# A change to a kernel

A Trainium2 kernel in raw Bass. Each change is traced through the code before it is run; then its result is given, and at the end why.

## The inputs

From the reference program:

~~~python
D_MODEL = 1024
BATCH = 1
SEQ = 512
DEPTH = 1
GRID_W = 64
D_MIX = D_MODEL
EPS = 1e-6
CONV_W = 256
CONV_K = 3
NA_HEADS = 4
NA_DH = 64
NA_W = NA_HEADS * NA_DH
NA_KH = 8
NA_KW = 16
GDN_HEADS = 4
GDN_DK = 128
GDN_DV = 128
GDN_W = GDN_HEADS * GDN_DV
GDN_CONV_K = 3
GDN_CHUNK = 64
GDN_QKV = 2 * GDN_HEADS * GDN_DK + GDN_W
IN_SPLITS = (CONV_W, CONV_W, CONV_W, NA_W, NA_W, NA_W, GDN_QKV, GDN_W, 2 * GDN_HEADS, 2 * GDN_HEADS)
D_IN = 3 * CONV_W + 3 * NA_W + GDN_QKV + GDN_W + 4 * GDN_HEADS
N_GROUPS = 4
EXPERTS_PER_GROUP = 8
N_EXPERTS = N_GROUPS * EXPERTS_PER_GROUP
TOP_K = 2
D_EXPERT = 512
MOE_BLOCK = 256
CHUNK = 64
GM_BLOCK = 128
GM_GROUP_DIM = 128
GM_WIDTH = D_MODEL
GM_GROUPS = GM_WIDTH // GM_GROUP_DIM
HG_DK = 128
HG_DV = 128
HG_HEADS = D_MODEL // 128
HG_KWIDTH = HG_HEADS * HG_DK
HG_WIDTH = HG_HEADS * HG_DV
HG_CHUNK = 16
D_FF = -((-8 * D_MODEL) // (3 * 256)) * 256
PLE_DIM = 256
ALPHA = (2.0 * DEPTH) ** 0.25
BETA = (8.0 * DEPTH) ** -0.25
def setup_inputs(seed=0):
    out = dict(first_inputs(seed))
    for name, value in second_inputs(seed + 1).items():
        if name != "x":
            out[name + "_2"] = value
    for name, value in third_inputs(seed + 2).items():
        if name != "x":
            out[name + "_3"] = value
    return out
def setup_inputs(seed=0):
    import zlib
    import numpy as np
    out = dict(_drawn_inputs(seed))
    spreads = {}
    factors = {'gdn_norm_w': 2.909,
     'router_group_b': 4.058,
     'router_expert_b': 3.47,
     'post_norm1_3': 8.0,
     'conv_b_3': 2.783,
     'conv_ln_g_3': 2.692,
     'conv_b_out_3': 2.743,
     'lambda_q1_3': 8.0,
     'lambda_k1_3': 6.316,
     'head_norm_3': 3.004,
     'pre_norm2_3': 2.756}
    for name, (base, spread) in spreads.items():
        noise = np.random.default_rng([zlib.crc32(name.encode()), seed]).standard_normal(out[name].shape)
        drawn = base * np.exp(spread * noise) if base else spread * noise
        out[name] = __import__('jax').numpy.asarray(drawn.astype(out[name].dtype))
    for name, factor in factors.items():
        out[name] = (out[name] * factor).astype(out[name].dtype)
    return out
~~~

## The kernel

This version passes the check below. Parts that the changes do not touch are left out, as marked.

~~~python
from contextlib import ExitStack
import concourse.bass as bass
from concourse import mybir
ALU = mybir.AluOpType
ACT = mybir.ActivationFunctionType
AX_X = mybir.AxisListType.X
F32 = mybir.dt.float32
R = mybir.dt.float32r
I32 = mybir.dt.int32
U32 = mybir.dt.uint32
P = 128
T = 512
TT = T // P
D = 1024
KD = D // P
# ... lines 16 to 18 left out
NA_H, NA_DH, GRID, NA_ROWS = 4, 64, 64, 8
# ... lines 20 to 108 left out
    def cols(c0, n, step=512):
# ... lines 110 to 180 left out
        g.also = None
        held[slot], slot = g, (slot + 1) % places
        g.first_tile = tile
        tile += g.tiles
        used += g.tiles == 0 and not g.apart
        g.release = ("tile_ready", tile) if g.tiles else ("partial_ready", used)
# ... lines 187 to 191 left out
def build(nc, w, out):
    L, order = plan(w)
    ctx = ExitStack()
    with ctx:
        sems = {}
        def sem(name):
            if name not in sems:
                sems[name] = ctx.enter_context(nc.semaphore(name))
            return sems[name]
        def signal(name):
            return sem(CHAIN_OF[name][0])
        def seen(name, value):
            chain, base = CHAIN_OF[name]
            return sem(chain), base + value
# ... lines 206 to 220 left out
        def parts(ap):
            for at, n, twin in twins[ap.tensor.name]:
                if at <= ap.offset < at + n:
                    return bass.AP(tensor=twin, offset=ap.offset - at, ap=[[n, P]] + [list(d) for d in ap.ap[1:]])
            raise ValueError("no parts there")
# ... lines 226 to 234 left out
        small = sb("small", [P, 384])
        bank = [ctx.enter_context(nc.psum_tensor(f"bank{i}", [P, 512], F32)) for i in range(8)]
# ... lines 237 to 239 left out
        def sq(name):
            return square[:, SQ[name], :]
# ... lines 242 to 248 left out
        eps = small[:, 0:1]
# ... lines 250 to 259 left out
            def step(ins):
                eng.wait_ge(sem(name), then(ins, name))
# ... lines 262 to 264 left out
        def bank_free(pe, tile):
            if tile >= 4:
                pe.wait_ge(sem("tile_read"), tile - 3)
# ... lines 268 to 280 left out
                    mm.then_inc(sem("tile_ready"), 1)
# ... lines 282 to 287 left out
                mm.then_inc(sem("tile_ready"), 1)
# ... lines 289 to 301 left out
                        mm.then_inc(sem("tile_ready"), 1)
# ... lines 303 to 305 left out
        class Slice:
# ... lines 307 to 310 left out
            def raw(self):
                t = ring_tile(self.g)
                return t[:, :, self.m * P:(self.m + 1) * P] if self.k0 is None else t[:, self.k0:self.k0 + 2, :]
# ... lines 314 to 327 left out
                    slices[-1].free = ("tile_ready", g.first_tile + m + 1)
# ... lines 329 to 341 left out
        def split_high(act, s, high, rhs=None, rhs_high=None):
# ... lines 343 to 349 left out
        def split_low(eng, s, high, rhs=None, rhs_high=None, rhs_low=None):
# ... lines 351 to 359 left out
        def project_begin(pe, slices, high, r_high, r_low, ready, first):
            for i, s in enumerate(slices):
                tile, w_high = s.g.first_tile + s.m, s.shaped(high(s.q % 2))
                pe.wait_ge(sem("split_low"), s.q + 1)
                bank_free(pe, tile)
                for k in range(s.g.kt):
                    if i == 0:
                        pe.wait_ge(*ready(k))
                    out = bank[tile % 4][:]
                    pe.matmul(out, parts(w_high[:, k, :]), parts(r_high(k)), start=(k == 0), stop=False)
                    pe.matmul(out, parts(s.raw()[:, k, :]), parts(r_high(k)), start=False, stop=False)
            for i, s in enumerate(slices):
                tile, w_high = s.g.first_tile + s.m, s.shaped(high(s.q % 2))
                for k in range(s.g.kt):
                    if i == 0:
                        first(k)
                    mm = pe.matmul(bank[tile % 4][:], parts(w_high[:, k, :]), parts(r_low(k)), start=False,
                                   stop=(k == s.g.kt - 1))
                mm.then_inc(sem("tile_ready"), 1)
        def project_split(pe, slices, high, r_high, r_low, first=None, between=None, behind=None, among=None):
            for i, s in enumerate(slices):
# ... lines 381 to 383 left out
                w_high = s.shaped(high(s.q % 2))
# ... lines 385 to 395 left out
                mm.then_inc(sem("tile_ready"), 1)
# ... lines 397 to 412 left out
                        mm.then_inc(sem("tile_ready"), 1)
                if not ends:
                    mm.then_inc(sem(s.free[0]), 1)
        def project_deep_split(pe, slices, high, r_high, r_low, start=True):
            for s in slices:
                g = s.g
                ends = g.tiles > 0 and s.k0 + 2 == g.kt
                pe.wait_ge(sem("split_low"), s.q + 1)
                for m in range(4):
                    if start:
                        bank_free(pe, g.first_tile + m)
                    c = slice(m * P, (m + 1) * P)
                    for k in range(2):
                        t = slice(k * T, (k + 1) * T)
                        mm = three_passes(pe, bank[(g.first_tile + m) % 4][:], s.shaped(high(s.q % 2))[:, k, c],
                                          s.raw()[:, k, c], r_high(s.q % 2)[:, t], r_low(s.q % 2)[:, t],
                                          start and k == 0, ends and k == 1)
                    if ends:
                        mm.then_inc(sem("tile_ready"), 1)
                if not ends:
                    mm.then_inc(sem(s.free[0]), 1)
                start = ends
# ... lines 435 to 438 left out
        def read_tile(eng, tile, first=False):
            eng.wait_ge(sem("tile_ready"), tile + 1)
            if first and tile:
                eng.wait_ge(sem("tile_read"), tile)
            return bank[tile % 4]
        def tiles_of(*gs):
            return [g.first_tile + m for g in gs for m in range(g.tiles)]
        def norm_at(n, what, v):
            shifted = [m for m in NORMS if m in SHIFTED]
            centered = [m for m in NORMS if m in CENTERED]
            rows_ = [m for m in NORMS if m != "n3"]
            among, per = {"squared": (NORMS, KD), "summed": (NORMS, KD), "std": (NORMS, 1), "rstd": (NORMS, 1),
                          "scaled": (rows_, KD), "out": (shifted, KD), "mean": (centered, 1),
                          "centered": (centered, KD)}[what]
            return sem(f"norm_{what}"), among.index(n) * per + v
        def keep_busy(pe, n, b):
            for _ in range(n):
                pe.matmul(bank[b][:], sq("ones"), square[:, 0:4, :].rearrange("p a n -> p (a n)"), start=True, stop=True)
# ... lines 457 to 460 left out
        def norm_sum(pe, n, k, squares):
            pe.wait_ge(*norm_at(n, "squared", k + 1))
            pe.matmul(bank[4][:], sq("mean"), squares(k % 2), start=(k == 0),
                      stop=(k == KD - 1)).then_inc(sem("norm_summed"), 1)
# ... lines 465 to 469 left out
        def norm_pe(pe, n, src, squares, ready=(), mean=True):
# ... lines 471 to 474 left out
        def norm_square(eng, n, k, src, squares):
            if k >= 2:
                eng.wait_ge(*norm_at(n, "summed", k - 1))
            if eng.engine == mybir.EngineType.Activation:
                ins = eng.activation(squares(k % 2), src, ACT.Square)
            else:
                ins = eng.tensor_tensor(squares(k % 2), src, src, ALU.mult)
            ins.then_inc(sem("norm_squared"), 1)
# ... lines 483 to 487 left out
        def norm_act(act, n, src, squares, rstd, e, shift=None, dst=None, ready=(), func=ACT.Identity,
                     high=None, between=None, each=None, squared=False, var=None, also=None, begin=None):
            for s, v in ready:
                act.wait_ge(s, v)
            act.preload_act_table_set("natural_log_exp_and_others")
            for k in range(KD) if not squared else ():
                if n in CENTERED:
                    act.wait_ge(*norm_at(n, "centered", k + 1))
                if each:
                    act.wait_ge(*each(k))
                norm_square(act, n, k, src(k), squares)
            if between:
                between()
            if var is not None:
                act.wait_ge(sem("norm_var"), 1)
            norm_root(act, n, rstd, e, var)
            if begin:
                begin()
            if n in SHIFTED:
                for k in range(KD):
                    act.wait_ge(*norm_at(n, "scaled", k + 1))
                    out = parts(high(k)) if high else dst(k)
                    act.activation(out, dst(k), func, bias=shift(k)).then_inc(sem("norm_out"), 1)
                    if also and k:
                        also(k - 1)
                if also:
                    also(KD - 1)
        def norm_dve(dve, n, src, rstd, gain, dst, xc=None, ready=(), between=None,
                     centre=None, last=None, also=None):
            for s, v in ready:
                dve.wait_ge(s, v)
            if n in CENTERED:
                dve.wait_ge(*norm_at(n, "mean", 1))
                for k in range(KD):
                    if centre:
                        ins = centre(k)
                    else:
                        ins = dve.tensor_tensor(xc(k), src(k), bank[5][:], ALU.subtract)
                    ins.then_inc(sem("norm_centered"), 1)
            if between:
                between()
            dve.wait_ge(*norm_at(n, "rstd", 1))
            if last:
                last()
            for k in range(KD):
                dve.scalar_tensor_tensor(dst(k), xc(k) if n in CENTERED else src(k), gain(k), rstd, ALU.mult,
                                         ALU.mult).then_inc(sem("norm_scaled"), 1)
                if also and k:
                    also(k - 1)
            if also:
                also(KD - 1)
        X = lambda k: x[:, k, :]
        Hn = lambda k: h[:, k, :]
        W = lambda i: A[:, i, :]
        nv = A[:, 10:12, :].rearrange("p a (b n) -> p (a b) n", b=2)
        bias = A[:, 36:44, :].rearrange("p a n -> p (a n)").rearrange("p (h n) -> p h n", h=NA_H)
# ... lines 544 to 547 left out
            act.dma_start(square[:, :, :], w["squares"]).then_inc(sem("squares_in"), 16)
# ... lines 549 to 575 left out
            mm.then_inc(sem("tile_ready"), 1)
# ... lines 577 to 580 left out
            dve.tensor_tensor(heads(t), heads(b[:]), spread(sq("ident"), 4), ALU.mult).then_inc(sem("tile_read"), 1)
            dve.wait_ge(sem("tile_read"), g.first_tile + 1)
            dve.tensor_reduce(mod_raw[:, j:j + 4], heads(t), AX_X, ALU.add).then_inc(signal("ada_summed_up"), 1)
        def ada_sum(dve, g, cond, step, ks=range(KD)):
# ... lines 585 to 599 left out
            dve.tensor_copy(mod_raw[:, j:j + 4], b[:, 0:4]).then_inc(sem("tile_read"), 1)
            dve.wait_ge(sem("tile_read"), g.first_tile + 1)
# ... lines 602 to 607 left out
            mm.then_inc(sem("tile_ready"), 1)
# ... lines 609 to 624 left out
            act.activation(mod_raw[:, j:j + 4], b[:, 0:4], ACT.Copy).then_inc(sem("tile_read"), 1)
# ... lines 626 to 630 left out
                dve.wait_ge(sem("tile_read"), g.first_tile + 1)
# ... lines 632 to 644 left out
        class ValueSlice(Slice):
            def raw(self):
                return ring_tile(self.g)[:, self.k0:self.k0 + 4, 256:512]
# ... lines 648 to 655 left out
            s.free = ("tile_ready", kv.first_tile + m + 1)
        for s in value_slices:
            s.free = ("tile_ready", kv.first_tile + kv.tiles)
# ... lines 659 to 686 left out
            mm.then_inc(sem("tile_ready"), 1)
            in_project(pe, kv_slices[:1])
            sum_apart_pe(pe, L["ada6"][0])
            pe.wait_ge(sem("tile_read"), g.first_tile + 1)
# ... lines 691 to 704 left out
                mm.then_inc(sem("tile_ready"), 1)
# ... lines 706 to 736 left out
                act.activation(W(12 + j), b[:], ACT.Copy).then_inc(sem("tile_read"), 1)
# ... lines 738 to 743 left out
            act.activation(ab_rows, b[0:16, :], ACT.Copy).then_inc(sem("tile_read"), 1)
            b = read_tile(act, kv.first_tile)
            act.activation(W(8), b[:], ACT.Copy).then_inc(sem("tile_read"), 1)
# ... lines 747 to 751 left out
            act.activation(W(9), b[:], ACT.Copy).then_inc(sem("tile_read"), 1)
# ... lines 753 to 755 left out
                act.activation(nv[:, t, :], b[:, 0:256], ACT.Copy).then_inc(sem("tile_read"), 1)
# ... lines 757 to 765 left out
                act.activation(W(dst), b[:], ACT.Copy).then_inc(sem("tile_read"), 1)
# ... lines 767 to 771 left out
                act.activation(W(24 + j), b[:], ACT.Silu).then_inc(sem("tile_read"), 1)
# ... lines 773 to 797 left out
                dve.wait_ge(sem("tile_read"), tile + 1)
# ... lines 799 to 816 left out
                dve.wait_ge(sem("tile_read"), L["cc_in"][0].first_tile + 4)
# ... lines 818 to 859 left out
            pe.wait_ge(sem("tile_read"), L["xq_in"][0].first_tile + 4)
            scores(0)
            pe.wait_ge(sem("tile_read"), L["z_in"][0].first_tile + 4)
# ... lines 863 to 979 left out
        def gdn_softplus_act(act):
            sp = tmp[:, 32:64]
# ... lines 982 to 1295 left out
        def scan_act(act):
            for i in range(GN):
                if i == 1:
                    act.wait_ge(*seen("scan_zero", 2))
                for g in range(2):
# ... lines 1301 to 1303 left out
                    for jj in range(2):
                        j = 2 * g + jj
                        ins = act.activation(v_new[:, j * P:(j + 1) * P], bank[g][:, (2 + jj) * P:(3 + jj) * P], ACT.Copy,
                                             scale=beta_step[:, i, j:j + 1])
# ... lines 1308 to 1361 left out
                act.wait_ge(sem("tile_read"), L["out"][0].first_tile + j + 1)
# ... lines 1363 to 1369 left out
                    .then_inc(sem("tile_read"), 1)
# ... lines 1371 to 1471 left out
        def route_dve(dve):
# ... lines 1473 to 1483 left out
            raw = bank[4][:, 0:144].rearrange("p (t n) -> p t n", t=TT)
# ... lines 1485 to 1620 left out
            sp.wait_ge(sem("tile_ready"), L["out"][-1].first_tile + 4)
# ... lines 1622 to 1735 left out
                dve.tensor_scalar(gain_mean(k), sq("mean"), col("final_norm_w", k), None, ALU.mult)
# ... lines 1737 to 1830 left out
        TMP = lambda i: W(44 + i)
# ... lines 1832 to 1849 left out
        def block1_pe(pe):
# ... lines 1851 to 1881 left out
        def block1_act(act):
            setup_act(act)
            norm_act(act, "n1", X, n1_sq, n1_r, eps, shift=lambda k: mod[:, k:k + 1], dst=Hn,
                     high=in_x_high, begin=lambda: in_begin_act(act), ready=((sem("x_in"), 16), seen("small_set", 1)))
# ... lines 1886 to 1907 left out
        def block1_dve(dve):
# ... lines 1909 to 1925 left out
            norm_dve(dve, "n1", X, n1_r, lambda k: mod[:, 8 + k:9 + k], Hn, between=modulation,
                     also=lambda k: in_low(dve, k))
# ... lines 1928 to 2035 left out
                    dve.tensor_tensor(v_tok(t)[:, c], b[:], row2(3)[:, c], ALU.add).then_inc(sem("tile_read"), 1)
# ... lines 2037 to 2062 left out
            dve.wait_ge(sem("tile_read"), L["u2"][-1].first_tile + 4)
# ... lines 2064 to 2077 left out
                dve.wait_ge(sem("tile_read"), tile + 1)
# ... lines 2079 to 2082 left out
            dve.wait_ge(sem("tile_ready"), L["ga2"][-1].first_tile + 4)
# ... lines 2084 to 2091 left out
                    act.wait_ge(sem("tile_read"), g.first_tile + t + 1)
# ... lines 2093 to 2107 left out
                act.activation(W(j), b[:], ACT.Copy).then_inc(sem("tile_read"), 1)
# ... lines 2109 to 2115 left out
                    .then_inc(sem("tile_read"), 1)
# ... lines 2117 to 2169 left out
                dve.wait_ge(sem("tile_read"), tile + 1)
# ... lines 2171 to 2182 left out
                    dve.tensor_tensor(i_tok(t)[:, c], b[:], bias_i[:, c], ALU.add).then_inc(sem("tile_read"), 1)
                for s in group[3:]:
                    split_low(dve, s, fqi_high)
            dve.wait_ge(sem("tile_ready"), L["i2"][-1].first_tile + 4)
# ... lines 2187 to 2189 left out
            dve.wait_ge(sem("tile_read"), L["i2"][-1].first_tile + 4)
# ... lines 2191 to 2199 left out
                    mm.then_inc(sem("tile_ready"), 1)
                between(i)
        def wo_mean(pe, k):
            pe.wait_ge(sem("tile_read"), L["wo2"][0].first_tile + k + 1)
# ... lines 2204 to 2266 left out
        def hg_dve(dve):
# ... lines 2268 to 2276 left out
            def differences(j):
                dve.wait_ge(*seen("hg_b", 2 * j + 2))
                for i, span in enumerate(SPANS):
                    half = span // 2
# ... lines 2281 to 2289 left out
            def products(j):
# ... lines 2291 to 2294 left out
                for i, span in enumerate(SPANS):
                    half = span // 2
# ... lines 2297 to 2347 left out
                dve.tensor_tensor(W(16 + j), W(16 + j), b[:], ALU.mult).then_inc(sem("tile_read"), 1)
                dve.wait_ge(sem("tile_read"), tile + 1)
# ... lines 2350 to 2357 left out
                dve.scalar_tensor_tensor(X(j), X(j), ALPHA, b[:], ALU.mult, ALU.add).then_inc(sem("tile_read"), 1)
        def hg_act(act):
            def exps_within(j):
                act.wait_ge(*seen("hg_b", 2 * j + 1))
                act.activation(hg_q0(j), hg_b16(j), ACT.Exp).then_inc(signal("hg_exp"), 1)
                act.activation(hg_k0(j), hg_b16(j), ACT.Exp, scale=-1.0).then_inc(signal("hg_exp"), 1)
                act.wait_ge(*seen("hg_b", 2 * j + 2))
                act.activation(hg_start(j), hg_b128(j), ACT.Exp).then_inc(signal("hg_exp"), 1)
                act.activation(decays[:, 4 * j:4 * j + 4], hg_b128(j).rearrange("p (a n) -> p a n", n=P)[:, :, P - 1],
                               ACT.Exp).then_inc(signal("hg_exp"), 1)
            def exps_between(j):
                act.wait_ge(*seen("hg_d", 2 * j + 1))
                act.activation(hg_levels(j), hg_levels(j), ACT.Exp).then_inc(signal("hg_exp"), 1)
                act.wait_ge(*seen("hg_d", 2 * j + 2))
                act.activation(hg_end(j), hg_end(j), ACT.Exp).then_inc(signal("hg_exp"), 1)
            def out_copy(j):
                act.wait_ge(*seen("hg_o", j + 1))
                act.activation(W(24 + j), bank[5][:], ACT.Copy).then_inc(signal("hg_out"), 1)
            exps_within(0)
            exps_between(0)
            for j, tile in enumerate(tiles_of(*L["g2"])):
# ... lines 2379 to 2387 left out
                act.activation(W(16 + j), bank[6][:], ACT.Copy).then_inc(signal("hg_ktok"), 1)
                b = read_tile(act, tile, j == 0)
                act.activation(h[:, j, :], b[:], ACT.Identity, bias=col("b_in_2", 40 + j)).then_inc(sem("tile_read"), 1)
            out_copy(HH - 1)
            def log(j):
                act.wait_ge(*seen("hg_summed", j + 1))
                act.activation(hg_r(j), bank[4 + j % 2][:], ACT.Ln, bias=eps, scale=1.0 / P).then_inc(sem("hg_logged"), 1)
            act.wait_ge(*seen("hg_out", HH))
            act.preload_act_table_set("natural_log_exp_and_others")
            for j in range(HH):
                if j >= 2:
                    act.wait_ge(*seen("hg_summed", j - 1))
                act.activation(hg_square(j), W(24 + j), ACT.Square).then_inc(signal("hg_squared"), 1)
# ... lines 2401 to 2404 left out
            for j in range(HH):
                act.activation(hg_r(j), hg_r(j), ACT.Exp, scale=-0.5).then_inc(signal("hg_std"), 1)
            act.wait_ge(sem("tile_read"), L["g2"][-1].first_tile + 4)
            for j in range(HH):
                act.activation(h[:, j, :], h[:, j, :], ACT.Silu).then_inc(sem("hg_gates"), 1)
            for j, tile in enumerate(tiles_of(*L["gb2"])):
                b = read_tile(act, tile)
                act.activation(W(16 + j), b[:], ACT.Sigmoid, bias=col("b_in_2", 56 + j)).then_inc(sem("tile_read"), 1)
# ... lines 2413 to 2472 left out
        def ffn2_act(act):
            for j, tile in enumerate(tiles_of(*L["pg2"])):
                split_high(act, ffn_slices[j + 2], ffn_high)
                b = read_tile(act, tile, j == 0)
                act.activation(W(22 + j), b[:], ACT.Sigmoid, bias=col("b_ple_gate_2", j)).then_inc(sem("tile_read"), 1)
                act.wait_ge(*seen("x1_split", j + 1))
                act.activation(X(j), X(j), ACT.Identity, bias=col("ln1_b_2", j)).then_inc(sem("x1_shifted"), 1)
                if j == 3:
                    for k in range(2):
                        act.wait_ge(*seen("p_turned", k + 1))
                        act.activation(p_t(k), bank[6 + k][:], ACT.Copy).then_inc(signal("p_ready"), 1)
# ... lines 2484 to 2489 left out
                    act.activation(W(at), b[:], ACT.Silu).then_inc(sem("tile_read"), 1)
# ... lines 2491 to 2498 left out
            for j, s in enumerate(down_slices):
                if j == 1:
                    act.wait_ge(sem("tile_ready"), up_tiles[-1] + 1)
                if j == DEEP2 - 1:
                    act.wait_ge(sem("tile_read"), up_tiles[-1] + 1)
# ... lines 2504 to 2506 left out
                if j == 3:
                    act.wait_ge(*seen("lam_sums", 1))
                    act.activation(lam_sum, lam_sum, ACT.Exp).then_inc(signal("lam_exp"), 1)
# ... lines 2510 to 2513 left out
            dve.scalar_tensor_tensor(X(j), X(j), ALPHA, b[:], ALU.mult, ALU.add).then_inc(sem("tile_read"), 1)
        def down_add(dve, j):
            dve.wait_ge(sem("tile_read"), L["down2"][2 if j < 4 else 5].first_tile + j % 4 + 1)
# ... lines 2517 to 2563 left out
        def block2_pe(pe):
# ... lines 2565 to 2570 left out
        def block2_act(act):
            block2_loads(act)
            n3_ln0_act(act)
            norm_act(act, "ln0", X, TMP, W(46), ln_eps, shift=lambda k: col("ln0_b_2", k), dst=X, var=W(46), high=x0_high,
                     squared=True)
# ... lines 2576 to 2589 left out
        def block2_dve(dve):
            lb_dve(dve)
            step = ordered(dve, "ln0_dve")
            for i in range(4):
                dve.wait_ge(*norm_at("n3", "squared", 2 * i + 2))
# ... lines 2595 to 2597 left out
            def variance():
                dve.wait_ge(*norm_at("n3", "rstd", 1))
# ... lines 2600 to 2602 left out
                dve.wait_ge(*norm_at("ln0", "summed", KD))
                dve.tensor_tensor(W(46), bank[4][:], square3, ALU.mult).then_inc(sem("norm_var"), 1)
            def x0_split(k):
                dve.wait_ge(*norm_at("ln0", "out", k + 1))
# ... lines 2607 to 2614 left out
            def x1_low(k):
                dve.wait_ge(*norm_at("ln1", "out", k + 1))
# ... lines 2617 to 2624 left out
        def block2_sync(sp):
            sp.wait_ge(sem("moe_written"), 1)
# ... lines 2627 to 2629 left out
        gain1, gain2 = small[:, 96:104], small[:, 104:112]
# ... lines 2631 to 2706 left out
        def in3_act(act):
# ... lines 2708 to 2719 left out
            for n, tile in enumerate(rope_tiles):
# ... lines 2721 to 2724 left out
                act.activation(W(14 + n % 2), b[:], ACT.Copy).then_inc(sem("tile_read"), 1)
            for j, g in enumerate(L["v3"]):
                for i in range(3):
                    split_next(32 + 4 * j + i)
                for t in range(TT):
                    b = read_tile(act, g.first_tile + t)
                    act.activation(v3_tok(t)[:, 512 * j:512 * j + 512], b[:], ACT.Copy).then_inc(sem("tile_read"), 1)
# ... lines 2732 to 2750 left out
        def in3_dve(dve):
# ... lines 2752 to 2783 left out
            for n, tile in enumerate(rope_tiles):
                raw, dst, t = W(14 + n % 2), W(24 + n), W(10 + n % 2)
# ... lines 2786 to 2811 left out
        def diff_pe(pe):
            pe.wait_ge(*norm_at("conv_ln", "std", 1))
            pe.wait_ge(*norm_at("conv_ln", "centered", KD))
# ... lines 2815 to 2832 left out
            def co_piece(n):
# ... lines 2834 to 2838 left out
                w_high = s.shaped(coo_high(s.q % 2))
# ... lines 2840 to 2889 left out
        def diff_act(act):
            def exps(u):
# ... lines 2892 to 2896 left out
                for j in range(2):
                    act.activation(probs(u, j)[:, 0:n], bank[4 + 2 * (u % 2) + j][:, 0:n], ACT.Exp,
                                   bias=d_max(u)[:, j:j + 1], scale=SCALE3, accum_out=d_sum(u)[:, j:j + 1])\
                        .then_inc(signal("diff_exp"), 1)
            def copy_t(u):
# ... lines 2902 to 2905 left out
                act.activation(probs_t(u)[:, 0:n], bank[0][:, 0:n], ACT.Copy).then_inc(signal("diff_probs_t"), 1)
            def rows_of(u):
# ... lines 2908 to 2916 left out
                if i == DIFF_H - 1:
# ... lines 2918 to 2921 left out
                    act.activation(d_square(q), d_square(q), ACT.Exp, scale=-0.5).then_inc(signal("diff_std"), 1)
            act.preload_act_table_set("natural_log_exp_and_others")
            for u in range(len(dunits)):
# ... lines 2925 to 2929 left out
                for k in range(2 * u, min(2 * u + 2, KD)):
                    act.wait_ge(*norm_at("conv_ln", "out", k + 1))
# ... lines 2932 to 3022 left out
        ff2_slices = deep_slices(*L["ff2"])
        DEEP3 = len(ff2_slices) // 2
        for i in range(2):
            ff2_slices[i].before = ff1_slices[len(ff1_slices) - 2 + i]
        assert ff1_slices[-2].q % 2 == ff2_slices[0].q % 2
        ff2_first = ff2_slices[0].q % 2
        deep_rhs_high = lambda slot: two(44) if slot == ff2_first else in_h(0)
        deep_rhs_low = lambda slot: two(46) if slot == ff2_first else in_h(2)
        ff2_square = lambda j: Hn(4 + j)
        ff1_high = lambda slot: two(40 + 2 * slot)
        ff1_early, ff1_next = ff1_slices[:2], ff1_slices[2:4]
        ff1_next_high = lambda slot: two(24 + 2 * slot)
        for i in range(2):
            ff1_next[i].before, ff1_slices[4 + i].before = None, ff1_early[i]
# ... lines 3037 to 3042 stand in the diff
            project_split(pe, wo3_slices, coo_high, lambda k: W(8 + k), W,
                          first=lambda k: pe.wait_ge(sem("merged3_split"), 5 + k // 4),
# ... lines 3045 to 3068 stand in the diff
                bank_free(pe, s.g.first_tile + s.m)
            for k in range(KD):
                pe.wait_ge(sem("u3_high"), k + 1)
                for s in ff1_early:
                    out = bank[(s.g.first_tile + s.m) % 4][:]
                    pe.matmul(out, parts(s.shaped(ff1_high(s.q % 2))[:, k, :]), parts(u3_high(k)), start=(k == 0),
                              stop=False)
                    pe.matmul(out, parts(s.raw()[:, k, :]), parts(u3_high(k)), start=False, stop=False)
                if k:
                    norm_sum(pe, "pre2", k - 1, TMP)
            norm_sum(pe, "pre2", KD - 1, TMP)
            for i, s in enumerate(ff1_early):
                for k in range(KD):
                    if i == 0:
                        pe.wait_ge(sem("u3_low"), k + 1)
                    mm = pe.matmul(bank[(s.g.first_tile + s.m) % 4][:], parts(s.shaped(ff1_high(s.q % 2))[:, k, :]),
                                   parts(u3_low(k)), start=False, stop=(k == KD - 1))
                mm.then_inc(sem("tile_ready"), 1)
        def ff2_out(act, half):
# ... lines 3088 to 3095 stand in the diff
                act.activation(ff2_square(j), W(32 + j), ACT.Square).then_inc(sem("norm_squared"), 1)
        def out3_act(act):
            for n in range(3, 6):
                merged_high(act, n)
            split_high(act, coo_slices[9], coo_high)
            for j, tile in enumerate(tiles_of(*L["wo3"])):
                if j + 10 < len(coo_slices):
                    split_high(act, coo_slices[j + 10], coo_high)
                if j == 5:
                    act.activation(parts(shift3[:, :, 0:1]), mod[:, 24:32].rearrange("p (k n) -> p k n", n=1), ACT.Copy)\
                        .then_inc(sem("shift3_high"), 1)
                for s in ff1_slices[:1] if j == 5 else ff1_slices[1:4] if j == 6 else ():
                    split_high(act, s, early3_high(s))
                b = read_tile(act, tile, j == 0)
                norm_square(act, "post1", j, b[:], TMP)
                act.activation(W(16 + j), b[:], ACT.Copy).then_inc(sem("tile_read"), 1)
            norm_act(act, "post1", lambda k: W(16 + k), TMP, W(46), eps, squared=True)
            for k in range(KD):
                act.wait_ge(*seen("x_att", k + 1))
# ... lines 3115 to 3121 stand in the diff
                split_high(act, ff2_slices[j], ff1_high, ff2_rhs(j), deep_rhs_high)
            for j, tile in enumerate(tiles_of(*L["ff1"])):
                if j < 2:
                    split_high(act, ff1_slices[j + 4], ff1_high)
                elif 4 <= j < len(ff1_slices) - 2:
                    split_high(act, ff1_slices[j + 2], ff1_high)
                elif j >= 4:
                    ff2_high(j - D_FF3 // P + 2)
                if j < 2:
# ... lines 3131 to 3144 stand in the diff
                split_low(dve, s, coo_high)
            dve.wait_ge(sem("shift3_high"), 1)
            dve.tensor_tensor(parts(shift3[:, :, 1:2]), mod[:, 24:32].rearrange("p (k n) -> p k n", n=1),
                              parts(shift3[:, :, 0:1]), ALU.subtract).then_inc(sem("shift3_split"), 1)
            for s in ff1_slices[:4]:
                split_low(dve, s, early3_high(s))
            dve.wait_ge(sem("tile_read"), L["wo3"][-1].first_tile + 4)
            def x_att(k):
                dve.wait_ge(*norm_at("post1", "scaled", k + 1))
                dve.tensor_tensor(X(k), X(k), W(16 + k), ALU.add).then_inc(signal("x_att"), 1)
            def u3_lows():
                for k in range(KD):
                    dve.wait_ge(sem("u3_high"), k + 1)
                    dve.scalar_tensor_tensor(parts(u3_low(k)), X(k), mod[:, 32 + k:33 + k], parts(u3_high(k)), ALU.mult,
# ... lines 3159 to 3166 stand in the diff
                                         ALU.subtract).then_inc(signal("h3_split"), 1)
            norm_dve(dve, "post1", lambda k: W(16 + k), W(46), lambda k: gain1[:, k:k + 1], lambda k: W(16 + k), also=x_att)
# ... lines 3169 to 3174 stand in the diff
                    dve.tensor_scalar(W(j), W(j), shift3_out[:, j:j + 1], 0.0, ALU.add, ALU.max)\
                        .then_inc(sem("ff1_rooted"), 1)
                    split_low(dve, ff1_slices[j + 4], ff1_high)
                else:
                    dve.tensor_scalar(W(j), b[:], 0.0, None, ALU.max).then_inc(sem("tile_read"), 1)
                if 4 <= j < len(ff1_slices) - 2:
                    split_low(dve, ff1_slices[j + 2], ff1_high)
                elif j >= 4:
                    n = j - D_FF3 // P + 2
# ... lines 3184 to 3194 stand in the diff
            diff_pe(pe)
            out3_pe(pe)
        def block3_act(act):
            norm_act(act, "pre1", X, TMP, W(46), eps, shift=lambda k: mod[:, k:k + 1], dst=Hn, squared=True,
                     high=in3_x_high)
            in3_act(act)
            diff_act(act)
            out3_act(act)
        def block3_dve(dve):
            for k in range(KD):
                dve.wait_ge(*norm_at("ln2", "out", k + 1))
                norm_square(dve, "pre1", k, X(k), TMP)
            def in3_first():
                for s in in3_slices[:2]:
                    split_low(dve, s, in3_high)
            def h3_low(k):
                dve.wait_ge(*norm_at("pre1", "out", k + 1))
                dve.scalar_tensor_tensor(parts(Hn(k)), Hn(k), mod[:, k:k + 1], parts(in3_x_high(k)), ALU.add,
                                         ALU.subtract).then_inc(signal("h3_in_split"), 1)
            norm_dve(dve, "pre1", X, W(46), lambda k: mod[:, 8 + k:9 + k], Hn, between=in3_first, also=h3_low)
# ... lines 3215 to 3244 stand in the diff
        @block.sync
        def _(sp):
            for f in sync_program:
                f(sp)
        @block.tensor
        def _(pe):
# ... lines 3251 to 3264 left out
def squares():
# ... lines 3266 to 3342 left out
~~~

## The check

Each version is built for the chip and then run in the instruction-level simulator with its race detector on. The run must end, and the outputs must be finite and agree with the reference within bounds. A version can fail by a data race, a semaphore race, a deadlock, NaN or inf, wrong values, a read of memory that it has not written, or a refusal by the build. The simulator fills memory that was never written with NaN and refuses most reads of bytes that still belong to an earlier tile.

## Change 1, to the kernel above

~~~diff
--- before.py
+++ after.py
@@ -3037,6 +3037,7 @@
         u3_high, u3_low = (lambda k: W(16 + k)), (lambda k: W(8 + k))
         shift3 = W(47)[:, 0:2 * KD].rearrange("p (k n) -> p k n", n=2)
         shift3_out = small[:, 184:186]
+        shift3_bank = lambda i: bank[(ff1_next[i].g.first_tile + ff1_next[i].m) % 4]
         early3_high = lambda s: ff1_next_high if s in ff1_next else ff1_high
         ff2_rhs = lambda j: two(2 * (j % DEEP3))
         def out3_pe(pe):
@@ -3045,24 +3046,60 @@
                           behind=lambda k: norm_sum(pe, "post1", k, TMP))
             norm_sum(pe, "post1", KD - 1, TMP)
             ff1_early_pe(pe)
-            project_begin(pe, ff1_next, ff1_next_high, lambda k: W(32 + k), Hn, lambda k: norm_at("pre2", "out", k + 1),
+            project_begin(pe, ff1_next, ff1_next_high, lambda k: W(32 + k), Hn, lambda k: x_turn_pe(pe, k) or norm_at("pre2", "out", k + 1),
                           lambda k: pe.wait_ge(*seen("h3_split", k + 1)))
             project_split(pe, ff1_slices[4:], ff1_high, lambda k: W(32 + k), Hn)
             project_deep_split(pe, ff2_slices[:DEEP3 + 6], ff1_high, deep_rhs_high, deep_rhs_low)
             for k in range(4):
-                norm_sum(pe, "post2", k, lambda i, k=k: ff2_square(k))
-            project_deep_split(pe, ff2_slices[DEEP3 + 6:], ff1_high, deep_rhs_high, deep_rhs_low, False)
+                pe.wait_ge(*norm_at("post2", "squared", k + 1))
+                f_sum_pe(pe, k, ff2_square(k))
+            pe.wait_ge(sem("f_gained"), 4)
+            for t in range(TT):
+                if t == 3:
+                    project_deep_split(pe, ff2_slices[DEEP3 + 6:DEEP3 + 8], ff1_high, deep_rhs_high, deep_rhs_low, False)
+                    pe.wait_ge(sem("f_kept"), 1)
+                for k in range(4):
+                    mm = pe.transpose(bank[5 + t % 3][:, k * P:(k + 1) * P], W(32 + k)[:, t * P:(t + 1) * P], sq("ident"))
+                mm.then_inc(sem("f_turned"), 1)
+            project_deep_split(pe, ff2_slices[DEEP3 + 8:], ff1_high, deep_rhs_high, deep_rhs_low, False)
+            pe.wait_ge(sem("f_kept"), TT)
             for k in range(4, KD):
-                norm_sum(pe, "post2", k, TMP)
+                pe.wait_ge(sem("f_squared"), k - 3)
+                f_sum_pe(pe, k, f_square(k)).then_inc(sem("f_summed"), 1)
+                pe.wait_ge(sem("f_gained"), k + 1)
+                for t in range(TT):
+                    mm = pe.transpose(f_bank(t)[:, (k - 4) * P:(k - 3) * P], W(32 + k)[:, t * P:(t + 1) * P], sq("ident"))
+            mm.then_inc(sem("f_turned"), 1)
+        f_square = lambda k: W(4 + k)
+        f_bank = lambda t: bank[5 + t] if t < 3 else bank[tiles_of(*L["ff2"])[4] % 4]
+        f_mean, f_rstd = small[:, 188:192], small[:, 192:196]
+        def f_sum_pe(pe, k, squares):
+            for t in range(TT):
+                mm = pe.matmul(bank[4][:, KD * t + k:KD * t + k + 1], squares[:, t * P:(t + 1) * P], sq("mean")[:, 0:1],
+                               start=True, stop=True)
+            return mm
+        def x_turn_pe(pe, g):
+            pe.wait_ge(*seen("x_att", 4 * (g // TT) + 4))
+            if g >= 3:
+                pe.wait_ge(sem("x_turn_kept"), g - 2)
+            for k in range(4):
+                mm = pe.transpose(bank[5 + g % 3][:, k * P:(k + 1) * P],
+                                  X(4 * (g // TT) + k)[:, (g % TT) * P:(g % TT + 1) * P], sq("ident"))
+            mm.then_inc(sem("x_turned"), 1)
+        def x_turn_act(act, g):
+            act.wait_ge(sem("x_turned"), g + 1)
+            act.activation(W(28 + g) if g < TT else X(g - TT), bank[5 + g % 3][:], ACT.Copy).then_inc(sem("x_turn_kept"), 1)
         def ff1_early_pe(pe):
             pe.wait_ge(sem("shift3_split"), 1)
+            for s in ff1_next:
+                bank_free(pe, s.g.first_tile + s.m)
             for i, s in enumerate(ff1_early):
                 w_high = s.shaped(ff1_high(s.q % 2))
                 pe.wait_ge(sem("split_low"), s.q + 1)
                 for k in range(KD):
-                    pe.matmul(bank[5 + i][:, 0:2], parts(w_high[:, k, :]), parts(shift3[:, k, :]), start=(k == 0),
+                    pe.matmul(shift3_bank(i)[:, 0:2], parts(w_high[:, k, :]), parts(shift3[:, k, :]), start=(k == 0),
                               stop=False)
-                    mm = pe.matmul(bank[5 + i][:, 0:2], parts(s.raw()[:, k, :]), parts(shift3[:, k, :]), start=False,
+                    mm = pe.matmul(shift3_bank(i)[:, 0:2], parts(s.raw()[:, k, :]), parts(shift3[:, k, :]), start=False,
                                    stop=(k == KD - 1))
                 mm.then_inc(sem("shift3_mapped"), 1)
             for s in ff1_early:
@@ -3088,8 +3125,9 @@
             for j, tile in enumerate(tiles_of(*L["ff2"])[4 * half:4 * half + 4]):
                 b = read_tile(act, tile, half == j == 0)
                 if half:
-                    norm_square(act, "post2", 4 + j, b[:], TMP)
-                act.activation(W(32 + 4 * half + j), b[:], ACT.Copy).then_inc(sem("tile_read"), 1)
+                    act.activation(f_square(4 + j), b[:], ACT.Square).then_inc(sem("f_squared"), 1)
+                else:
+                    act.activation(W(32 + j), b[:], ACT.Copy).then_inc(sem("tile_read"), 1)
         def ff2_squares(act):
             for j, tile in enumerate(tiles_of(*L["ff2"])[:4]):
                 act.wait_ge(sem("tile_read"), tile + 1)
@@ -3115,7 +3153,8 @@
                 act.activation(parts(u3_high(k)), X(k), ACT.Copy, scale=mod[:, 32 + k:33 + k]).then_inc(sem("u3_high"), 1)
                 norm_square(act, "pre2", k, X(k), TMP)
             norm_act(act, "pre2", X, TMP, W(46), eps, shift=lambda k: mod[:, 24 + k:25 + k], dst=Hn,
-                     squared=True, high=lambda k: W(32 + k))
+                     squared=True, high=lambda k: W(32 + k),
+                     also=lambda g: x_turn_act(act, g))
             def ff2_high(j):
                 if j < DEEP3:
                     act.wait_ge(*seen("ff1_squared", 2 * j + 2))
@@ -3131,14 +3170,23 @@
                     act.wait_ge(sem("ff1_rooted"), j + 1)
                 act.wait_ge(sem("tile_read"), tile + 1)
                 act.activation(W(j), W(j), ACT.Square).then_inc(signal("ff1_squared"), 1)
+                if 8 <= j < 8 + TT:
+                    act.activation(X(j - 4), W(20 + j), ACT.Copy).then_inc(sem("x_moved"), 1)
             for j in range(2, len(ff2_slices)):
                 ff2_high(j)
                 if j == DEEP3:
                     ff2_out(act, 0)
                 if j == DEEP3 + 1:
                     ff2_squares(act)
+                for t in (0, 1) if j == DEEP3 + 7 else (2,) if j == DEEP3 + 8 else (3,) if j == DEEP3 + 9 else ():
+                    act.wait_ge(sem("f_turned"), t + 1)
+                    act.activation(W(t), bank[5 + t % 3][:], ACT.Copy).then_inc(sem("f_kept"), 1)
+            act.preload_act_table_set("natural_log_exp_and_others")
             ff2_out(act, 1)
-            norm_act(act, "post2", lambda k: W(32 + k), TMP, W(46), eps, squared=True)
+            act.wait_ge(sem("f_mean"), 1)
+            act.activation(f_rstd, f_mean, ACT.Ln, bias=eps).then_inc(sem("f_logged"), 1)
+            act.wait_ge(sem("f_logged"), 1)
+            act.activation(f_rstd, f_rstd, ACT.Exp, scale=-0.5).then_inc(sem("f_rstd"), 1)
         def out3_dve(dve):
             step = ordered(dve, "out3_dve")
             for s in coo_slices[10:]:
@@ -3159,8 +3207,8 @@
                                              ALU.subtract).then_inc(sem("u3_low"), 1)
                 for i in range(2):
                     dve.wait_ge(sem("shift3_mapped"), i + 1)
-                    step(dve.tensor_copy(shift3_out[:, i:i + 1], bank[5 + i][:, 0:1]))
-                    step(dve.tensor_tensor(shift3_out[:, i:i + 1], shift3_out[:, i:i + 1], bank[5 + i][:, 1:2], ALU.add))
+                    step(dve.tensor_copy(shift3_out[:, i:i + 1], shift3_bank(i)[:, 0:1]))
+                    step(dve.tensor_tensor(shift3_out[:, i:i + 1], shift3_out[:, i:i + 1], shift3_bank(i)[:, 1:2], ALU.add))
             def h3_low(k):
                 dve.wait_ge(*norm_at("pre2", "out", k + 1))
                 dve.scalar_tensor_tensor(parts(Hn(k)), Hn(k), mod[:, 24 + k:25 + k], parts(W(32 + k)), ALU.add,
@@ -3169,6 +3217,8 @@
             norm_dve(dve, "pre2", X, W(46), lambda k: mod[:, 32 + k:33 + k], Hn, between=u3_lows, also=h3_low)
             for j, tile in enumerate(tiles_of(*L["ff1"])):
                 b = read_tile(dve, tile, j == 0)
+                if j >= 28:
+                    dve.wait_ge(sem("x_moved"), j - 27)
                 if j < 2:
                     dve.tensor_tensor(W(j), b[:], W(46), ALU.mult).then_inc(sem("tile_read"), 1)
                     dve.wait_ge(sem("tile_read"), tile + 1)
@@ -3184,11 +3234,25 @@
                     split_low(dve, ff2_slices[n], ff1_high, ff2_rhs(n), deep_rhs_high, deep_rhs_low)
             for j in range(2, len(ff2_slices)):
                 split_low(dve, ff2_slices[j], ff1_high, ff2_rhs(j), deep_rhs_high, deep_rhs_low)
-            dve.wait_ge(sem("tile_read"), L["ff2"][-1].first_tile + 4)
-            def x_done(k):
-                dve.wait_ge(*norm_at("post2", "scaled", k + 1))
-                dve.tensor_tensor(X(k), X(k), W(32 + k), ALU.add).then_inc(signal("x_done"), 1)
-            norm_dve(dve, "post2", lambda k: W(32 + k), W(46), lambda k: gain2[:, k:k + 1], lambda k: W(32 + k), also=x_done)
+                if j == DEEP3 + 3:
+                    for k in range(4):
+                        dve.wait_ge(*norm_at("post2", "squared", k + 1))
+                        dve.tensor_scalar(W(32 + k), W(32 + k), gain2[:, k:k + 1], None, ALU.mult)\
+                            .then_inc(sem("f_gained"), 1)
+            for k, tile in enumerate(tiles_of(*L["ff2"])[4:], 4):
+                b = read_tile(dve, tile)
+                dve.tensor_scalar(W(32 + k), b[:], gain2[:, k:k + 1], None, ALU.mult).then_inc(sem("f_gained"), 1)
+            dve.wait_ge(sem("f_summed"), 4)
+            dve.tensor_reduce(f_mean, bank[4][:, 0:TT * KD].rearrange("p (t k) -> p t k", k=KD), AX_X, ALU.add)\
+                .then_inc(sem("f_mean"), 1)
+            dve.wait_ge(sem("f_rstd"), 1)
+            for i in range(2 * TT):
+                t = i % TT
+                if i == TT:
+                    dve.wait_ge(sem("f_turned"), TT + 1)
+                dve.scalar_tensor_tensor(x_turned(i), W(t) if i < TT else f_bank(t)[:], f_rstd[:, t:t + 1], x_turned(i),
+                                         ALU.mult, ALU.add).then_inc(signal("x_done"), 1)
+        x_turned = lambda i: X(4 + i) if i < TT else X(i - TT)
         def block3_pe(pe):
             norm_pe(pe, "pre1", X, TMP)
             in3_pe(pe)
@@ -3215,30 +3279,15 @@
             in3_dve(dve)
             diff_dve(dve)
             out3_dve(dve)
-        def final_pe(pe):
-            keep_busy(pe, 7, 0)
-            for i in range(2 * TT):
-                if i % TT == 0:
-                    pe.wait_ge(*seen("x_done", 4 * (i // TT) + 4))
-                if i >= 4:
-                    pe.wait_ge(sem("final_copied"), i - 3)
-                for k in range(4):
-                    mm = pe.transpose(bank[4 + i % 4][:, k * P:(k + 1) * P],
-                                      X(4 * (i // TT) + k)[:, (i % TT) * P:(i % TT + 1) * P], sq("ident"))
-                mm.then_inc(sem("final_turned"), 1)
-        def final_act(act):
-            for i in range(2 * TT):
-                act.wait_ge(sem("final_turned"), i + 1)
-                act.activation(W(i), bank[4 + i % 4][:], ACT.Copy).then_inc(sem("final_copied"), 1)
         def final_sync(sp):
             for i in range(2 * TT):
-                sp.wait_ge(sem("final_copied"), i + 1)
-                sp.dma_start(out.rearrange("b (t p) (c n) -> t p c (b n)", p=P, c=2)[i % TT][:, i // TT, :], W(i))\
+                sp.wait_ge(*seen("x_done", i + 1))
+                sp.dma_start(out.rearrange("b (t p) (c n) -> t p c (b n)", p=P, c=2)[i % TT][:, i // TT, :], x_turned(i))\
                     .then_inc(sem("stored"), 16)
             sp.wait_ge(sem("stored"), 16 * 2 * TT)
         sync_program = (block1_sync, block2_sync, final_sync)
-        tensor_program = (block1_pe, block2_pe, block3_pe, final_pe)
-        scalar_program = (block1_act, block2_act, block3_act, final_act)
+        tensor_program = (block1_pe, block2_pe, block3_pe)
+        scalar_program = (block1_act, block2_act, block3_act)
         vector_program = (block1_dve, block2_dve, block3_dve)
         pool_program = (block1_pool,)
         block = ctx.enter_context(nc.Block())
~~~

### Trace

1. Hunks, in order.
- `shift3_bank(i)`: the bank of the tile of `ff1_next[i]`, replacing banks 5 and 6 for the shift sums.
- `out3_pe`: `x_turn_pe` runs inside `ready`; `f_sum_pe` writes columns of bank 4; transposes of `W(32+k)` go to banks 5 to 7 and `f_bank(3)`. New semaphores: `x_turned`, `x_turn_kept`, `f_kept`, `f_turned`, `f_squared`, `f_summed`, `f_gained`.
- `ff1_early_pe`: two more `bank_free` calls.
- `ff2_out`: the second half squares into `W(8..11)`, with no copy and no `tile_read`.
- `out3_act`: `x_turn_act`, `x_moved`, `f_kept` copies into `W(0..3)`, and Ln then Exp on four columns of `small`.
- `out3_dve`: new bank for the shift, waits on `x_moved`, gains, mean, and the final add.
- The final PE and ACT programs go; the stores read `x_turned(i)`.

2. Shift banks. The four slices `ff1_slices[:4]` have consecutive tiles n..n+3, so they have four distinct banks. `bank_free` of n+2 and n+3 waits for `tile_read` n-1 and n, which means every wo3 tile has been read. ACT increments these in its wo3 loop, and PE has already passed `norm_sum(pe, "post1", KD - 1, TMP)`, which needs that loop's last square. No new cycle appears. Could `project_begin` overwrite a shift sum before DVE reads it? DVE reads both inside `u3_lows`, which is `between`, ahead of the pre2 `scaled` signals. The first `start=True` into those banks follows `norm_at("pre2", "out", 1)`, which ACT signals after `scaled` 1. Ordered.

3. The callback `x_turn_pe(pe, k) or norm_at(...)`: `x_turn_pe` returns None, so the wait pair is passed on. It runs only for i == 0, hence g = 0..7. PE at g=0 writes bank 5, then waits for out 1. ACT gives out 1, out 2, then `also(0)`, which needs `x_turned` 1. PE at g=3 needs `x_turn_kept` 1, given by `also(0)`. At g=7 it needs 5, from `also(4)`, called after out 6, while PE has passed only out 7. ACT's `also(7)` needs `x_turned` 8, which PE gives before it waits for out 8. No deadlock. The open sums are in banks 0..3 and the transposes in 5..7.

4. X overwritten: `x_turn_act(4)` writes `X(0)`. Readers include transposes g=0..3 (done when `x_turned` is 5), DVE's `scaled` reads (ACT has waited for `scaled` 6), `u3_lows` (earlier), and ACT's own `u3_high` copy and pre2 square (covered by its wait for the pre2 `summed` count). g=5..7 write `X(1..3)` likewise. `h3_low` reads `Hn`, `mod` and `W(32+k)`, not X. Clean.

5. `W(28..31)` hold g=0..3. Does ACT's later read of them have its write behind it? `x_turn_kept` 5 gates PE's g=7, whose `x_turned` 8 ACT waits for, so the first five copies are known complete. At j=8 ACT does `X(4) <- W(28)`; at j=11, `X(7) <- W(31)`. Transposes of `X(4..7)` ended at `x_turned` 8. DVE writes `W(28)` at j=28 only after `x_moved` 1, and `W(31)` after `x_moved` 4. `ff1_next_high` occupies 24..27, `u3_high` 16..23 and `u3_low` 8..15, so there is no overlap.

6. The ff2 middle. The loop and `x_moved` indices give 32 ff1 tiles, hence 16 slices per ff2 half (DEEP3 = 16). PE finishes slices 0..21, then waits for post2 squares 1..4, which ACT gives at j=17. DVE scales `W(32..35)` at j=19, giving `f_gained` 4. PE turns t=0,1,2 into banks 5,6,7 and goes on to slices 22 and 23. ACT at j=23 waits for `f_turned` 1 and 2, both given before slice 22; its splits of 22 and 23 need slots freed by 20 and 21, which are done. PE then waits for `f_kept` 1 and puts t=3 in bank 5. ACT at j=24 takes t=2, and at j=25 takes t=3; PE has issued t=3 after slice 23. `f_kept` reaches 4. No cycle.

7. `W(0..3)` overwritten by those copies: `ff2_rhs` of j=16 and 17 reads them last. `f_turned` 1 follows `f_gained` 4, which DVE reaches after its split of j=19; that split waits for ACT's `split_high` of j=19, which comes after ACT's own reads. `W(8..11)` are last read at j=20 and 21; the squares wait for the final `tile_ready`, after all low splits. Ordered.

8. Sums: `f_sum_pe` writes column 8t+k with `start=True, stop=True`. The Trainium skill's PSUM page says a first matmul clears bits, not data, over the bank; no column accumulates, so the earlier columns remain. All 32 columns are written, k=0..3 early and 4..7 late. `sq("mean")[:, 0:1]` gives the token mean in each partition. DVE reduces k after `f_summed` 4. Ln with eps, a wait on `f_logged`, then Exp(-0.5x) gives the inverse root.

9. Late half: PE at k=4 waits for `f_squared` 1 and `f_gained` 5, so ACT and DVE have both read tile 4 before its bank becomes `f_bank(3)`. `f_kept` 4 frees banks 5..7. The last increment makes `f_turned` 5, which is what DVE waits for at i=4.

10. Concurrent PSUM reads. ACT runs `act.activation(f_square(4 + j), b[:], ACT.Square)` and DVE runs `dve.tensor_scalar(W(32 + k), b[:], ...)` on the same bank, both behind only `tile_ready`. Nothing orders the two. Is that a conflict? No byte is written by either, so memory ordering is intact. The Trainium skill's PSUM page, however, counts a ScalarE read with a VectorE read of one bank and quadrant as a collision on silicon. Whether the simulator's detector reports read against read is not shown. This stays open, as the one exposed place.

11. Output: `x_turned(i)` is `X(4+i)` for c=0 and `X(i-4)` for c=1, matching g=0..7. i=0..3 add `W(t)` (features 0..511, gain applied), and i=4..7 add `f_bank(t)`, whose columns are filled by k=4..7. One PSUM input per instruction is legal. `x_done` still counts eight, and the store waits for i+1. Removed waits: `final_copied` and `final_turned` go with their increments; the second half's `tile_read` and post2's `summed`, `rstd` and `scaled` lose their printed users together. The other users of `small` columns 188..196 and the semaphore total are left out.

12. Weighing: data, indices and counts agree, and no cycle was found. The riskiest new access on written data is the reuse of tile 4's bank, closed by `pe.wait_ge(sem("f_gained"), k + 1)` with `f_squared`. The remaining threat is the pair of unordered reads in step 10, which would be a bank conflict if the check counts reads against reads. A pass is the likelier forecast.

Verdict before the run: it passes the check (chance of passing: 70 in 100).

### Result

The version failed with a data race.

~~~text
PsumBankConflict: PSUM bank conflict (core 0): Activation READ(bank0) and the earlier DVE READ(bank0) both use PSUM bank 0, partitions 0-31, and nothing orders them: the earlier instruction is DVE instruction #2655 and engine Activation is only synchronized with DVE instructions through #2654.
Prior Instruction I-20799 : DVE TensorScalarPtr wait:S[tile_ready]>=325 out=[dt.float32@A_set+18432:[[24576, 128], [1, 512]]] in=[dt.float32@bank0_set:[[512, 128], [1, 512]], dt.float32@small_set+108:[[384, 128], [1, 1]]] op0=AluOpType.mult reverse0=False op1=AluOpType.bypass reverse1=False apply_transpose=False is_tensor_scalar_addr=False is_scalar_tensor_tensor=False is_tensor_tensor_scan=False negate_second_output=False  update:S[f_gained]++1
Current Instruction I-16151 : ACT Activation wait:S[tile_ready]>=325 out=[dt.float32@A_set+4096:[[24576, 128], [1, 512]]] in=[dt.float32@bank0_set:[[512, 128], [1, 512]], 0, 1, 0] func=ActivationFunctionType.Square  update:S[f_squared]++1
~~~

## Trying a fix

Step 10 names this fault: ACT's Square into `f_square(4)` (A_set+4096) and DVE instruction #2655, the gain into `W(36)` (A_set+18432), both read bank0 behind only `tile_ready` 325. DVE must wait for `f_squared` before each late gain; ACT's squares await no late gain.

~~~diff
--- before.py
+++ after.py
@@ -3242,4 +3242,5 @@
             for k, tile in enumerate(tiles_of(*L["ff2"])[4:], 4):
                 b = read_tile(dve, tile)
+                dve.wait_ge(sem("f_squared"), k - 3)
                 dve.tensor_scalar(W(32 + k), b[:], gain2[:, k:k + 1], None, ALU.mult).then_inc(sem("f_gained"), 1)
             dve.wait_ge(sem("f_summed"), 4)
~~~

The counts `k - 3` run 1 to 4 and match ACT's four squares, so each bank is read by ACT, then by DVE. ACT's squares need only `tile_ready` and the earlier `f_turned`, so no cycle appears, and PE already waits for both readers before it reuses the bank. No increment changes. A second fault hidden behind this one, such as an overlap in `small` columns 188 to 196, is the main risk left. Chance of passing: 85 in 100.

The patched version passed the check.

The passing run confirms that ordering the two reads clears the race and that no second fault lay behind it in the check; the patched version was not run on a chip. The patch cures the fault. It gives up the overlap of ACT's square with DVE's late gain on the same tile, for each of the four late tiles. A wait in ACT on `f_gained` at `k + 1`, before each late square, would order the same pairs the other way round; no run tested it.

## Why change 1 failed

The bank rule decides the case: ScalarE and VectorE may not access one PSUM bank and quadrant at once, and two reads count, as the Trainium skill's PSUM page states. Before the change ACT alone read these tiles, the square and then the copy, on one engine.

A chip would be exposed to harm too: by that page, colliding reads mostly return wrong data and the execute ends with status 1004. Not run on a chip.

The trace in hindsight. Step 10 found the exact pair and quoted both lines, then left it open, saying that "Whether the simulator's detector reports read against read is not shown". Step 12 went on to forecast a pass. The PSUM page cited there already counts reads against reads as a collision, and the check covers data races. Two engines released by the same `tile_ready` value, with no wait between them, should have decided the verdict.

Step 9 looked at the same two reads but asked only whether both precede PE's reuse of the bank. Its `f_squared` and `f_gained` waits sit on PE, so they order PE after each reader and do not order the readers with each other.

Step 12 also named the reuse of tile 4's bank as the riskiest new access on written data. That place is ordered, and it stands unchanged in the patched version, which passed. The trace named no second fault, and the run showed none.

To carry over. When a change lets a second engine read a PSUM tile that one engine alone read before, look for a semaphore wait, direct or through another engine, that orders one reader after the other: a shared wait on the producer, or a later engine waiting for both, does not keep ScalarE and VectorE off the same bank and quadrant.
